# A change to a kernel

A Trainium2 kernel in Tile for eight cores. Each change is traced through the code before it is run; then its result is given, and at the end why.

## The inputs

From the reference program:

~~~python
D_MODEL = 1024
BATCH = 1
SEQ = 1024
DEPTH = 2
N_AB_LAYERS = (DEPTH + 1) // 2
N_C_LAYERS = DEPTH // 2
RG_WIDTH = D_MODEL
RG_BLOCKS = 8
RG_BLOCK_DIM = RG_WIDTH // RG_BLOCKS
RG_CONV = 4
RG_C = 8.0
HG_WIDTH = D_MODEL
HG_HEAD_DIM = 128
HG_HEADS = HG_WIDTH // HG_HEAD_DIM
HG_CHUNK = 64
AB_IN_WIDTH = 2 * RG_WIDTH + 4 * HG_WIDTH
AB_MIX_WIDTH = RG_WIDTH + HG_WIDTH
AB_SPLITS = [RG_WIDTH, 2 * RG_WIDTH, 2 * RG_WIDTH + HG_WIDTH,
             2 * RG_WIDTH + 2 * HG_WIDTH, 2 * RG_WIDTH + 3 * HG_WIDTH]
RW_WIDTH = 2 * D_MODEL
RW_HEAD_DIM = 64
RW_HEADS = RW_WIDTH // RW_HEAD_DIM
RW_LORA = 64
RMS_EPS = 1e-6
GN_EPS = 64e-5
kernel_name = "hybrid_rglru_hgrn2_rwkv7_trunk"
_first_inputs = setup_float32
_narrow_inputs = setup_float32
~~~

The reference program's inputs, by name, type and shape, before any split over the cores:

~~~text
x: bfloat16 [1, 1024, 1024]
ab_norm_g: bfloat16 [1, 1024]
ab_w_in: bfloat16 [1, 1024, 6144]
rg_conv_w: bfloat16 [1, 4, 1024]
rg_conv_b: bfloat16 [1, 1024]
rg_w_a: bfloat16 [1, 8, 128, 128]
rg_b_a: bfloat16 [1, 1024]
rg_w_x: bfloat16 [1, 8, 128, 128]
rg_b_x: bfloat16 [1, 1024]
rg_lambda: bfloat16 [1, 1024]
hg_lb_logits: bfloat16 [2, 1024]
hg_norm_g: bfloat16 [1, 128]
ab_w_out: bfloat16 [1, 2048, 1024]
c_norm_g: bfloat16 [1, 1024]
c_mu: bfloat16 [1, 6, 1024]
c_w_r: bfloat16 [1, 1024, 2048]
c_w_k: bfloat16 [1, 1024, 2048]
c_w_v: bfloat16 [1, 1024, 2048]
c_w_g: bfloat16 [1, 1024, 2048]
c_w0: bfloat16 [1, 2048]
c_w1: bfloat16 [1, 1024, 64]
c_w2: bfloat16 [1, 64, 2048]
c_a0: bfloat16 [1, 2048]
c_a1: bfloat16 [1, 1024, 64]
c_a2: bfloat16 [1, 64, 2048]
c_k_k: bfloat16 [1, 2048]
c_k_a: bfloat16 [1, 2048]
c_r_k: bfloat16 [1, 32, 64]
c_lnx_g: bfloat16 [1, 2048]
c_lnx_b: bfloat16 [1, 2048]
c_w_o: bfloat16 [1, 2048, 1024]
final_g: bfloat16 [1024]
~~~

## The kernel

This version passes the check below. Parts that the changes do not touch are left out, as marked.

~~~python
import math
from contextlib import ExitStack
from concourse import bass, mybir
from concourse import masks as cmasks
BF = mybir.dt.bfloat16
F32 = mybir.dt.float32
AF = mybir.ActivationFunctionType
OP = mybir.AluOpType
G8 = [list(range(8))]
AX = ("core_a", "core_b", "hbm")
W = 130
NEG = -math.exp(-0.5)
def input_shard_spec():
    return {
        "rg_conv_w": (None, None, AX),
        "rg_conv_b": (None, AX),
        "rg_w_a": (None, AX, None, None),
        "rg_b_a": (None, AX),
        "rg_w_x": (None, AX, None, None),
        "rg_b_x": (None, AX),
        "rg_lambda": (None, AX),
        "hg_lb_logits": (None, AX),
# ... lines 23 to 36 left out
PA = [
# ... lines 38 to 45 left out
PB = [
# ... lines 47 to 56 left out
def flat_rows(ap, n):
    nd = len(ap.shape)
    f = ap[tuple(slice(None) for _ in range(nd))].flatten()
    return f.rearrange("(r f) -> r f", r=n)
def kernel(tc, ins, outs):
    nc = tc.nc
    V, S, P, T = nc.vector, nc.scalar, nc.gpsimd, nc.tensor
    pid = nc.partition_id()
    E = mybir.EngineType
    CORE3 = {E.Activation, E.DVE, E.PE, E.Pool}
    def mm(out, lhsT, rhs, start=True, stop=True):
        T.matmul(out, lhsT, rhs, start=start, stop=stop, skip_group_check=True)
    def act(out, in_, func, bias=None, scale=1.0, accum_out=None):
        kw = {}
        if bias is not None:
            kw["bias"] = bias
        if accum_out is not None:
            kw["accum_out"] = accum_out
        S.activation(out, in_, func, scale=scale, **kw)
    def ln_exp():
        S.preload_act_table_set("natural_log_exp_and_others")
    def exp_tanh():
        S.preload_act_table_set("exp_and_others")
    def warm(ps, src, n):
        for _ in range(n):
            mm(ps, ident[:], src)
    def flat(x):
        return x.rearrange("p a b -> p (a b)")
    def blk(x):
        return x.rearrange("p (c t) -> p c t", c=8)
    def blk4(x):
        return x.rearrange("p (c t) -> p c t", c=4)
    def a2a(out, in_, pattern, after=None):
        with tc.collective(replica_groups=G8, shared_outs=[out], sems=1) as cc:
            (recv,) = cc.sems
            inc = cc.remote_dma_broadcast_einops(out, in_, remote_sem=recv, **pattern)
            if after is not None:
                after()
            cc.wait_inc(recv, inc, acquire=[out])
    AG = dict(repeat="R p a f -> S p a R f")
    H = [slice(0, 512), slice(512, 1024)]
    HB = [slice(0, 4), slice(4, 8)]
    st_all = ExitStack()
    with st_all:
# ... lines 101 to 107 left out
        ident = cp.tile([128, 128], BF, name="ident")
        prowA = cp.tile([128, 128], BF, name="prowA")
        prowB = cp.tile([128, 128], BF, name="prowB")
        eps = cp.tile([128, 6], F32, name="eps")
        wrk = [wp.tile([128, 8, 256], BF, name=f"wrk{i}") for i in range(3)]
        wrk.append(wg_.tile([128, 8, 256], BF, name="wrk3"))
        lora1 = wp.tile([128, 8, 128], BF, name="lora1")
        lora2 = wp.tile([128, 256], BF, name="lora2")
        wab = wp.tile([128, 2, 128], BF, name="wab")
        wout = wop.tile([128, 16, 1024], BF, name="wout")
        xown = hp.tile([128, 1024], BF, name="xown")
        xh = hp.tile([8, 1024], BF, name="xh")
        esel = hp.tile([8, W], BF, name="esel")
        ish = hp.tile([128, W], BF, name="ish")
        yg = hp.tile([128, 2, 8, W], BF, name="yg")
        DM = hp.tile([128, 48, 128], BF, name="DM")
        hT = rp.tile([128, 8, W], BF, name="hT")
        lT = rp.tile([128, 8, 128], BF, name="lT")
        xig = rp.tile([128, 8, 128], BF, name="xig")
        GG = [rp.tile([128, 8], F32, name=f"GG{p}") for p in range(2)]
        hc = rp.tile([128, 16], F32, name="hc")
        m2 = cp.tile([128, 256], BF, name="m2")
        mL = cp.tile([128, 128], BF, name="mL")
        ones = cp.tile([128, 128], BF, name="ones")
        obd = cp.tile([128, 128], BF, name="obd")
        obdh = cp.tile([128, 128], BF, name="obdh")
        cbd = cp.tile([128, 128], BF, name="cbd")
        bdm = cp.tile([128, 2, 128], BF, name="bdm")
        esrc = cp.tile([8, 9], BF, name="esrc")
        PC = {}
# ... lines 138 to 142 left out
        pcols = [cp.tile([128, npar[s_]], F32, name=f"pcol{s_}") for s_ in range(2)]
        def col(name, i=0, n=1):
            s_, o = PC[name]
            return pcols[s_][:, o + i : o + i + n]
        def diag(out, cols, n):
            P.affine_select(
                out=out,
                in_=cols.unsqueeze(2).broadcast_to([128, n, 128]),
                compare_op=OP.is_equal,
                fill=0.0,
                base=0,
                pattern=[[0, n], [-1, 128]],
                channel_multiplier=1,
            )
        lwstk, hpstk = ExitStack(), ExitStack()
        hph = hpstk.enter_context(tc.psum_pool(name="hph", bufs=1))
        with lwstk:
            lw = lwstk.enter_context(tc.sbuf_pool(name="l1w", bufs=1))
            win = [lw.tile([128, 8, 128], BF, name=f"win{j}") for j in range(6)]
            xnT = lw.tile([128, 8, 8, 128], BF, name="xnT")
            def ldw(j):
                nc.sync.dma_start(
                    out=win[j][:],
                    in_=ins["ab_w_in"][0, :, bass.ds(pid * 128 + j * 1024, 128)].rearrange("(k p) f -> p k f", p=128),
                )
# ... lines 168 to 171 left out
            ):
                gbc = xp.tile([128, 1024], BF, name="gbc")
                xn = xp.tile([128, 1024], BF, name="xn")
                xo = xp.tile([128, 8, 128], BF, name="xo")
                nc.sync.dma_start(out=xown[:], in_=ins["x"][0, bass.ds(pid * 128, 128), :])
                nc.sync.dma_start(out=gbc[:], in_=ins["ab_norm_g"][0:1, :].broadcast_to([128, 1024]))
                cmasks.make_identity(nc, ident[:])
                P.memset(prowA[:], 0.0)
                for i, v in enumerate((1e-6, 64e-5, 1.0, 1e-18, -math.log(2.0), 0.0)):
# ... lines 181 to 187 left out
                nc.sync.dma_start(out=wab[:, 0, :], in_=ins["rg_w_a"][0, 0])
                nc.sync.dma_start(out=wab[:, 1, :], in_=ins["rg_w_x"][0, 0])
                P.memset(prowB[:], 0.0)
                P.memset(esrc[:], 0.0)
                P.tensor_copy(esrc[:, 1:9], ident[0:8, 0:8])
                cmasks.make_upper_triangular(nc, m2[:, 0:128], val=1.0, diag=False)
                cmasks.make_upper_triangular(nc, m2[:, 128:256], val=1.0, diag=True)
                P.memset(ones[:], 1.0)
                P.memset(ish[:], 0.0)
                P.tensor_copy(ish[:, 2:W], ident[:])
                P.memset(esel[:], 0.0)
                ss = xp.tile([128, 1], F32, name="ss")
                rs = xp.tile([128, 1], F32, name="rs")
                junk = xp.tile([128, 1024], BF, name="junk")
# ... lines 202 to 204 left out
                tps = [xps.tile([128, 4, 128], BF, name="xps") for _ in range(2)]
# ... lines 206 to 211 left out
                wps = xps.tile([128, 512], F32, name="wps")
                warm(wps[:], gbc[:, 0:512], 12)
                S.copy(xo[:, 0:4], tps[0][:])
                V.tensor_copy(xo[:, 4:8], tps[1][:])
                def later():
                    P.memset(win[1][0:1, 0, 0:1], 0.0)
# ... lines 218 to 220 left out
                for name, n in PB:
                    o = PC[name][1]
                    nc.sync.dma_start(out=prowB[o : o + n, :], in_=flat_rows(ins[name], n))
                nc.sync.dma_start(out=xh[:], in_=ins["x"][0].rearrange("(a b) f -> a b f", b=128)[:, 127, :])
                nc.sync.dma_start(out=esel[:, 1:2], in_=esrc[:, bass.ds(pid, 1)])
# ... lines 226 to 244 left out
            hps = [hph.tile([128, 3, W], F32, name=f"hps{i}") for i in range(3)]
            def hview(d):
                return hps[d // 3][:, d % 3, :]
            def hmix(c):
                for d in range(8):
                    for R_ in range(8):
                        mm(hview(d), wout[:, c * 8 + R_, d * 128 : d * 128 + 128], yg[:, c, R_, :], start=False, stop=(R_ == 7 and c == 1))
# ... lines 252 to 255 left out
            ):
                def pt(shape=None, dt=F32):
                    return pp.tile(shape or [128, 512], dt, name="pp")
# ... lines 259 to 261 left out
                dg = lp.tile([128, 4, 128], BF, name="dg")
                diag(dg[:], col("rg_conv_w", 0, 4), 4)
                sc = lp.tile([128, 16], F32, name="sc")
# ... lines 265 to 281 left out
                def proj(j, n):
                    ps = pt()
                    for k in range(8):
                        mm(ps[:], win[j][:, k, :], flat(xnT[:, k])[:, H[n]], start=(k == 0), stop=(k == 7))
                    return ps
                thf = lp.tile([128, 1024], F32, name="thf")
                for n in range(2):
                    ps = proj(3, n)
                    act(thf[:, H[n]], ps[:], AF.Tanh, scale=0.5)
                lf = lp.tile([128, 1024], F32, name="lf")
                ln_exp()
                act(lf[:], thf[:], AF.Ln, scale=sc[:, 8:9], bias=sc[:, 10:11])
                xa = lp.tile([128, 1028], BF, name="xa")
                P.memset(xa[:, 0:4], 0.0)
                ys = lp.tile([128, 2, 8, W], BF, name="ys")
                P.memset(ys[:, :, :, 0:2], 0.0)
                st = lp.tile([128, 8, 128], BF, name="st")
                P.memset(st[:, 0, :], 0.0)
                kf = lp.tile([128, 1024], F32, name="kf")
                cum = lp.tile([128, 1024], F32, name="cum")
# ... lines 302 to 314 left out
                sga = lp.tile([128, 1024], BF, name="sga")
                sgb = lp.tile([128, 1024], BF, name="sgb")
                def silu(dst, n, ps):
                    sg = lp.tile([128, 512], F32, name="sg", tag="sgrr", bufs=2)
                    act(sg[:], ps[:], AF.Tanh, scale=0.5)
                    V.scalar_tensor_tensor(dst[:, H[n]], sg[:], 1.0, ps[:], OP.add, OP.mult)
                xc = lp.tile([128, 1024], BF, name="xc")
# ... lines 322 to 326 left out
                cumn = lp.tile([128, 8, 128], F32, name="cumn")
                cb = blk(cum[:])
                V.tensor_tensor(cumn[:], cb, cb[:, :, 63:64].broadcast_to([128, 8, 128]), OP.subtract)
                gg = lp.tile([128, 8], F32, name="gg")
# ... lines 331 to 333 left out
                thr = lp.tile([128, 1024], F32, name="thr")
                thi = lp.tile([128, 1024], BF, name="thi")
# ... lines 336 to 342 left out
                ep = lp.tile([128, 8, 128], F32, name="ep")
                en = lp.tile([128, 8, 128], F32, name="en")
                tl = lp.tile([128, 1024], F32, name="tl")
                a = lp.tile([128, 1024], F32, name="a", tag="cum")
                asq = lp.tile([128, 1024], F32, name="asq", tag="lf")
                gx = lp.tile([128, 1024], F32, name="gx", tag="thf")
# ... lines 349 to 353 left out
                ki = lp.tile([128, 8, 128], BF, name="ki")
                ke = lp.tile([128, 7, 128], BF, name="ke")
# ... lines 356 to 358 left out
                qd = lp.tile([128, 8, 128], BF, name="qd")
# ... lines 360 to 367 left out
                vn = lp.tile([128, 8, 128], BF, name="vn")
# ... lines 369 to 375 left out
                ken = lp.tile([128, 7, 128], BF, name="ken")
# ... lines 377 to 381 left out
                sT = lp.tile([128, 8, 128], BF, name="sT")
# ... lines 383 to 389 left out
                hsf = lp.tile([128, 1024], F32, name="hsf", tag="lf")
# ... lines 391 to 415 left out
                rrs = []
                for c4 in range(2):
                    o2 = lp.tile([128, 512], BF, name="o2", bufs=2)
# ... lines 419 to 421 left out
                    rr = lp.tile([128, 512], F32, name="rr", tag="sgrr", bufs=2)
# ... lines 423 to 431 left out
                for d in range(8):
                    ds_ = slice(d * 128, d * 128 + 128)
                    mm(hview(d), xown[:, ds_], ish[:], start=(d % 3 == 0), stop=False)
                    mm(hview(d), xh[:, ds_], esel[:], start=False, stop=False)
                wps = pt()
                warm(wps[:], xnT[:, 0, 0:4, :].rearrange("p a b -> p (a b)"), 8)
                hmix(0)
                warm(wps[:], xnT[:, 0, 0:4, :].rearrange("p a b -> p (a b)"), 6)
        h2stk = ExitStack()
        hq = h2stk.enter_context(tc.sbuf_pool(name="hq", bufs=1, side="right"))
        lo = hq.tile([128, 128], BF, name="lo")
        xi = {i: hq.tile([128, 8, 128], BF, name=f"xi{i}") for i in (2, 1, 4, 0, 3)}
        xi[5] = xig
        vstk, tstk = ExitStack(), ExitStack()
        XV = {}
        with tc.psum_pool(name="ph", bufs=1) as ph, tc.manual_schedule(engines=CORE3):
# ... lines 448 to 455 left out
            sps = ph.tile([128, 256], F32, name="sps")
            h2 = hq.tile([128, 8, W], BF, name="h2")
# ... lines 458 to 461 left out
            for d in range(8):
                mm(sps[:, 0:W], ones[:], h2[:, d, :], start=(d == 0), stop=(d == 7))
            rst = hq.tile([128, W], F32, name="rst")
            rsb = hq.tile([128, W], F32, name="rsb")
            act(rst[:], sps[:, 0:W], AF.Ln, scale=1.0 / 1024, bias=eps[:, 0:1])
            act(rsb[:], rst[:], AF.Exp, scale=-0.5)
            u = hq.tile([128, 8, W], BF, name="u")
            dl = hq.tile([128, 8, 128], BF, name="dl")
# ... lines 470 to 473 left out
            def lerp(i):
                for n in range(2):
                    ps = ph.tile([128, 4, 128], F32, name="lerp", bufs=3)
                    for d4 in range(4):
                        d = 4 * n + d4
                        mm(ps[:, d4, :], ident[:], u[:, d, 2:130], start=(d4 == 0), stop=False)
                        mm(ps[:, d4, :], DM[:, i * 8 + d, :], dl[:, d, :], start=False, stop=True)
                    (S.copy if n == 0 else V.tensor_copy)(xi[i][:, HB[n]], ps[:])
# ... lines 482 to 487 left out
            XV[2] = vpb.tile([128, 8, 8, 128], BF, name="xv2")
# ... lines 489 to 499 left out
            for i in (0, 3, 5):
                lerp(i)
                if i != 5:
                    XV[i] = (vp if i == 3 else vpb).tile([128, 8, 8, 128], BF, name=f"xv{i}")
# ... lines 504 to 511 left out
        XV[5] = vgp.tile([128, 8, 8, 128], BF, name="xv5")
        a2a(XV[5][:], xi[5][:], AG)
        el = st_all.enter_context(tc.sbuf_pool(name="el", bufs=1, side="right", reuse_waits="tile"))
        AR = [el.tile([128, 8, 2, 128], BF, name=f"AR{p}") for p in range(2)]
        NB = [el.tile([128, 8, 128], BF, name=f"NB{p}") for p in range(2)]
        KI = [el.tile([128, 8, 128], BF, name=f"KI{p}") for p in range(2)]
        gate = el.tile([128, 2, 1024], BF, name="gate")
        bonv = el.tile([128, 2, 1024], BF, name="bonv")
        rk = el.tile([128, 2, 1024], BF, name="rk")
        VP = el.tile([128, 8, 2, 3, 64], BF, name="VP")
        V.memset(VP[:, :, :, 1, :], 0.0)
        pstk = ExitStack()
        pp = pstk.enter_context(tc.psum_pool(name="pp2", bufs=8))
        pstk.enter_context(tc.manual_schedule(engines=CORE3))
        def proj2(ps, wi, p, xv, n):
            for k in range(8):
                mm(ps[:], wrk[wi][:, k, p * 128 : p * 128 + 128], flat(xv[:, k])[:, H[n]], start=(k == 0), stop=(k == 7))
        def pt2():
            return pp.tile([128, 512], F32, name="pp2")
        kr = [tp.tile([128, 1024], BF, name=f"kr{p}") for p in range(2)]
        ri = [tp.tile([128, 1024], BF, name=f"ri{p}") for p in range(2)]
        tha = [tp.tile([128, 1024], BF, name=f"tha{p}") for p in range(2)]
        Wp = [tp.tile([128, 8, 129], BF, name=f"Wp{p}") for p in range(2)]
        Wn = [tp.tile([128, 8, 128], BF, name=f"Wn{p}") for p in range(2)]
        sss = {}
        order = [(n, p) for n in range(2) for p in range(2)]
        pend = None
        def ssq(item):
            (n_, p_), ksq_ = item
            ps2 = pt2()
            mm(ps2[:], obd[:], ksq_[:])
            sss[(n_, p_)] = ps2
        def kproj(n, p):
            ps = pt2()
            proj2(ps, 0, p, XV[2], n)
            V.tensor_copy(kr[p][:, H[n]], ps[:])
            ksq = tpb.tile([128, 512], BF, name="ksq", bufs=4)
            act(ksq[:], ps[:], AF.Square, scale=col("c_k_k", p))
            return ((n, p), ksq)
        def rinv(n, p):
            rl = tpb.tile([128, 512], F32, name="rl", bufs=2)
            act(rl[:], sss[(n, p)][:], AF.Ln)
            act(ri[p][:, H[n]], rl[:], AF.Exp, scale=-0.5)
        lTf = flat(lT[:])
        k00 = kproj(0, 0)
        k01 = kproj(0, 1)
        th = []
        for p in range(2):
            t_ = tpb.tile([128, 1024], F32, name="th", tag="thcn", bufs=2)
            for n in range(2):
                ps = pt2()
                mm(ps[:], lora2[0:64, p * 128 : p * 128 + 128], lTf[0:64, H[n]])
                act(t_[:, H[n]], ps[:], AF.Tanh, bias=hc[:, p : p + 1], scale=0.5)
            th.append(t_)
        for p in range(2):
            for n in range(2):
                ps = pt2()
                mm(ps[:], lora2[64:128, p * 128 : p * 128 + 128], lTf[64:128, H[n]])
                act(tha[p][:, H[n]], ps[:], AF.Tanh, bias=hc[:, 2 + p : 3 + p], scale=0.5)
        k10 = kproj(1, 0)
        k11 = kproj(1, 1)
        for k_ in (k00, k01):
            ssq(k_)
        ln_exp()
        wsc = []
        for p in range(2):
            cum = tpb.tile([128, 1025], F32, name="cum")
            V.memset(cum[:, 0:1], 0.0)
            V.tensor_tensor_scan(cum[:, 1:1025], ones[:, 0:1].broadcast_to([128, 1024]), th[p][:], 0.0, OP.add, OP.add)
            cb = blk(cum[:, 0:1024])
            mid = cb[:, :, 64:65]
            cn = tpb.tile([128, 8, 129], F32, name="cn", tag="thcn", bufs=2)
            V.tensor_tensor(cn[:, :, 0:128], cb, mid.broadcast_to([128, 8, 128]), OP.subtract)
            V.tensor_tensor(cn[:, :, 128:129], blk(cum[:, 1:1025])[:, :, 127:128], mid, OP.subtract)
            V.tensor_tensor(GG[p][:, 0:7].unsqueeze(2), cb[:, 1:8, 64:65], cb[:, 0:7, 64:65], OP.subtract)
            act(Wp[p][:], cn[:], AF.Exp, scale=0.5 * NEG)
            act(Wn[p][:], cn[:, :, 1:129], AF.Exp, scale=-0.5 * NEG)
            if p == 0:
                rinv(0, 0)
                rinv(0, 1)
            act(GG[p][:, 0:7], GG[p][:, 0:7], AF.Exp, scale=0.5 * NEG)
        def kpart(n, p):
            hn = H[n]
            d_ = {}
            def f1():
                kk = tp.tile([128, 512], BF, name="kk", bufs=2)
                V.tensor_scalar(kk[:], kr[p][:, hn], col("c_k_k", p), None, OP.mult)
                V.scalar_tensor_tensor(kk[:], ri[p][:, hn], 1e12, kk[:], OP.min, OP.mult)
                d_["kk"] = kk
            def f2():
                kk = d_["kk"]
                nb = tp.tile([128, 512], BF, name="nb", bufs=2)
                V.tensor_scalar(nb[:], tha[p][:, hn], -0.5, -0.5, OP.mult, OP.add)
                V.tensor_tensor(nb[:], nb[:], kk[:], OP.mult)
                V.tensor_tensor(NB[p][:, HB[n]], blk4(nb[:]), Wn[p][:, HB[n]], OP.mult)
                V.tensor_tensor(AR[p][:, HB[n], 0, :], blk4(kk[:]), Wp[p][:, HB[n], 0:128], OP.mult)
            def f3():
                kaf = tp.tile([128, 512], BF, name="kaf", bufs=2)
                V.tensor_scalar(kaf[:], tha[p][:, hn], hc[:, 4 + p : 5 + p], hc[:, 6 + p : 7 + p], OP.mult, OP.add)
                V.tensor_tensor(kaf[:], kr[p][:, hn], kaf[:], OP.mult)
                V.tensor_tensor(KI[p][:, HB[n]], blk4(kaf[:]), Wn[p][:, HB[n]], OP.mult)
                V.tensor_tensor(rk[:, p, hn], rk[:, p, hn], kaf[:], OP.mult)
            return [f1, f2, f3]
        def rpart(n, p):
            ps = pt2()
            proj2(ps, 1, p, XV[0], n)
            V.tensor_tensor(AR[p][:, HB[n], 1, :], blk4(ps[:]), Wp[p][:, HB[n], 1:129], OP.mult)
            act(rk[:, p, H[n]], ps[:], AF.Copy, scale=col("c_r_k", p))
        def vpart(ps, c):
            for j in range(2):
                for k in range(8):
                    mm(ps[:, j, :], XV[3][:, k, c + j, :], wrk[2][:, k, :], start=(j == 0 and k == 0), stop=(k == 7))
            for j in range(2):
                S.copy(VP[:, c + j, :, 0:3:2, :], ps[:, j, :].rearrange("p (a h v) -> p a h v", a=2, h=2))
        for n in range(2):
            for p in range(2):
                rpart(n, p)
                if n == 0:
                    for f in kpart(0, p):
                        f()
            if n == 0:
                for k_ in (k10, k11):
                    ssq(k_)
                rinv(1, 0)
                rinv(1, 1)
        for c in (0, 2):
            vpart(pp.tile([128, 2, 256], F32, name="pp2"), c)
# ... lines 639 to 641 left out
        oT = wo2.tile([128, 2, 8, 128], BF, name="oT")
        yT = wo2.tile([128, 2, 1024], BF, name="yT")
        NPQ = 4
        PQ = [[wo2.tile([128, 2, 2, 128], BF, name=f"PQ{i}{h}") for h in range(2)] for i in range(NPQ)]
# ... lines 646 to 648 left out
        St = wo2.tile([128, 2, 2, 128], BF, name="St")
        P.memset(St[:, 0], 0.0)
        late = {}
        def load_late():
# ... lines 653 to 655 left out
            wo = wo3.tile([128, 16, 1024], BF, name="wo")
# ... lines 657 to 661 left out
            fgb = wo3.tile([128, 1024], BF, name="fgb")
            nc.sync.dma_start(out=fgb[:], in_=ins["final_g"][:].unsqueeze(0).broadcast_to([128, 1024]))
            og = wo3.tile([128, 2, 8, 128], BF, name="og")
# ... lines 665 to 670 left out
        ):
            B = [dict() for _ in range(8)]
# ... lines 673 to 675 left out
            def pick(n):
                ca, cd = 50 + n * 0.84, 65 + n * 1.04
                if load[0] + ca <= load[1] + cd:
                    load[0] += ca
                    return 0
                load[1] += cd
                return 1
            def ev(out, in_, n):
                (S.copy if pick(n) == 0 else V.tensor_copy)(out, in_)
            def dve(n):
                load[1] += 65 + n * 1.04
            def hs(h):
                return slice(h * 64, h * 64 + 64)
            def vwin(c, p, h):
                return VP[:, c, p, h : h + 2, :].rearrange("p a b -> p (a b)")
            def pre(c):
                b = B[c]
                def s12(h, which):
                    def f():
                        key = "M1" if which == 0 else "M2"
                        if key not in b:
                            b[key] = ck.tile([128, 2, 2, 256], BF, name=key, bufs=5)
                        src = NB if which == 0 else KI
                        s = psp.tile([128, 2, 256], F32, name="ps")
                        for p in range(2):
                            mm(s[:, p, :], src[p][hs(h), c, :], AR[p][hs(h), c].rearrange("p a b -> p (a b)"), start=(p == 0))
                        dst = b[key][:, :, h]
                        if pick(512) == 0:
                            S.copy(dst, s[:])
                            P.affine_select(
                                out=dst.rearrange("p a (q t) -> p a q t", q=2),
                                in_=dst.rearrange("p a (q t) -> p a q t", q=2),
                                compare_op=OP.is_ge,
                                fill=0.0,
                                base=-1,
                                pattern=[[0, 2], [1, 2], [1, 128]],
                                channel_multiplier=-1,
                            )
                        else:
                            V.tensor_tensor(dst, s[:], m2b, OP.mult)
                    return f
                def s3(h):
                    def f():
                        if "X" not in b:
                            b["X"] = ck.tile([128, 2, 2, 128], BF, name="X", bufs=5)
                        s = psp.tile([128, 2, 128], F32, name="ps")
                        for p in range(2):
                            mm(s[:, p, :], AR[p][hs(h), c, 0, :], NB[p][hs(h), c, :], start=(p == 0))
                        V.tensor_tensor(b["X"][:, :, h], s[:], mLb, OP.mult)
                        dve(256)
                    return f
                def bkf():
                    b["dg"] = ck.tile([128, 2, 128], BF, name="dg", bufs=5)
                    for p in range(2):
                        P.tensor_scalar(b["dg"][:, p, :], ident[:], GG[p][:, c : c + 1], None, OP.mult)
                    b["BK"] = ck.tile([128, 2, 2, 128], BF, name="BK", bufs=5)
                    s = psp.tile([128, 2, 2, 128], F32, name="ps")
                    for p in range(2):
                        mm(s[:, p, 0, :], NB[p][:, c, :], b["dg"][:, p, :], start=(p == 0))
                        mm(s[:, p, 1, :], KI[p][:, c, :], b["dg"][:, p, :], start=False)
                    ev(b["BK"][:], s[:], 512)
                return [s12(0, 0), s3(0), s12(1, 0), s3(1), s12(0, 1), s12(1, 1)], ([bkf] if c < 7 else [])
            def r0(c):
                b = B[c]
                R = prp.tile([128, 2, 2, 128], F32, name="R")
# ... lines 741 to 747 left out
                Rs = ck.tile([128, 2, 2, 128], BF, name="Rs", bufs=5)
                ev(Rs[:], R[:], 512)
                b["Rs"] = Rs
            def level_a(c, lev):
# ... lines 752 to 754 left out
                if lev < 6:
                    nT = psp.tile([128, 2, 2, 128], F32, name="ps")
# ... lines 757 to 759 left out
                    XTn = ck.tile([128, 2, 2, 128], BF, name="XT", bufs=7)
                    ev(XTn[:], nT[:], 512)
                    if lev < 5:
                        nX = psp.tile([128, 2, 2, 128], F32, name="ps")
# ... lines 764 to 766 left out
                        Xn = ck.tile([128, 2, 2, 128], BF, name="Xn", bufs=7)
# ... lines 768 to 771 left out
            def level_b(c, lev):
# ... lines 773 to 777 left out
                if lev < 6:
                    Rn = ck.tile([128, 2, 2, 128], BF, name="Rs", bufs=5)
# ... lines 780 to 786 left out
            def post(c):
                b = B[c]
                def zf():
                    pq_ = b["PQ"]
                    z = psp.tile([128, 2, 128], F32, name="ps")
                    for p in range(2):
                        for h in range(2):
                            mm(z[:, p, :], pq_[h][:, p, 0, :], b["M1"][:, p, h, 128:256], start=(h == 0), stop=(h == 1))
                    b["Z"] = ck.tile([128, 2, 128], BF, name="Z")
                    for p in range(2):
                        V.tensor_tensor(b["Z"][:, p], z[:, p], AR[p][:, c, 1, :], OP.add)
                        dve(128)
                def mf():
                    pq_ = b["PQ"]
                    mt = psp.tile([128, 2, 128], F32, name="ps")
                    for p in range(2):
                        for h in range(2):
                            mm(mt[:, p, h * 64 : h * 64 + 64], pq_[h][:, p, 0, :], b["BK"][:, p, 0, h * 64 : h * 64 + 64], start=(p == 0 and h == 0), stop=True)
                    b["MT"] = ck.tile([128, 2, 128], BF, name="MT")
                    V.tensor_tensor(b["MT"][:], mt[:], b["dg"][:], OP.add)
                    dve(256)
                def sf():
                    pq_ = b["PQ"]
                    s_ = St[:, c % 2]
                    if c < 7:
                        sn = psp.tile([128, 2, 128], F32, name="ps")
                        for p in range(2):
                            for h in range(2):
                                mm(sn[:, p, hs(h)], b["BK"][:, p, 1, :], VP[:, c, p, 2 * h, :], start=(h == 0), stop=False)
                                mm(sn[:, p, hs(h)], b["BK"][:, p, 0, :], pq_[h][:, p, 1, hs(h)], start=False, stop=False)
                            mm(sn[:, p, :], b["MT"][:, p, :], s_[:, p, :], start=False, stop=True)
                        V.tensor_tensor(St[:, (c + 1) % 2], sn[:], bdm[:], OP.mult)
                        dve(256)
                def yf():
                    pq_ = b["PQ"]
                    s_ = St[:, c % 2]
                    y = psp.tile([128, 2, 128], F32, name="ps")
                    for p in range(2):
                        for h in range(2):
                            mm(y[:, p, :], vwin(c, p, h), b["M2"][:, p, h, 128:256], start=(h == 0), stop=False)
                            mm(y[:, p, :], pq_[h][:, p, 1, :], b["M1"][:, p, h, 128:256], start=False, stop=False)
                        mm(y[:, p, :], s_[:, p, :], b["Z"][:, p, :], start=False, stop=True)
                    ev(yT[:, :, c * 128 : c * 128 + 128], y[:], 256)
                return ([mf, zf, sf, yf]) if c < 7 else [zf, yf]
            def gpart(p, n):
                d_ = {}
                def f(j):
                    def g_():
                        if j == 0:
                            d_["ps"] = psp.tile([128, 512], F32, name="ps")
                        ps = d_["ps"]
                        for k in range(2 * j, 2 * j + 2):
                            mm(ps[:], wrk[3][:, k, p * 128 : p * 128 + 128], flat(XV[5][:, k])[:, H[n]], start=(k == 0), stop=(k == 7))
                        if j == 3:
                            sg = ck.tile([128, 512], F32, name="sg", bufs=2)
                            act(sg[:], ps[:], AF.Tanh, scale=0.5)
                            load[0] += 478
                            V.scalar_tensor_tensor(gate[:, p, H[n]], sg[:], 1.0, ps[:], OP.add, OP.mult)
                            dve(512)
                    return g_
                return [f(j) for j in range(4)]
            def bonus(p, n):
                d_ = {}
                def fa():
                    vt_ps = psp.tile([128, 4, 128], F32, name="ps")
                    for c4 in range(4):
                        c = 4 * n + c4
                        mm(vt_ps[:, c4, :], vwin(c, p, 0), ident[:], start=(c4 == 0), stop=False)
                        mm(vt_ps[:, c4, :], vwin(c, p, 1), ident[:], start=False, stop=True)
                    d_["vt"] = ck.tile([128, 512], BF, name="vt", bufs=2)
                    ev(d_["vt"][:], flat(vt_ps[:]), 512)
                def fb():
                    ps2 = psp.tile([128, 512], F32, name="ps")
                    mm(ps2[:], obdh[:], rk[:, p, H[n]])
                    V.tensor_tensor(bonv[:, p, H[n]], ps2[:], d_["vt"][:], OP.mult)
                    dve(512)
                return [fa, fb]
            def gn(c0, nc_):
# ... lines 865 to 867 left out
                def fa():
                    yc = psp.tile([128, 2, w_], F32, name="ps")
                    for p in range(2):
                        mm(yc[:, p, :], cbd[:], yT[:, p, sl], start=(p == 0))
                    y2 = ck.tile([128, 2, w_], BF, name="y2", bufs=2)
                    act(y2[:], yc[:], AF.Square)
                    load[0] += 478
                    d_.update(yc=yc, y2=y2)
                def fb():
                    vs = psp.tile([128, 2 * w_], F32, name="ps")
                    mm(vs[:], obd[:], flat(d_["y2"][:]))
                    rl = ck.tile([128, 2, w_], F32, name="rlg", bufs=1)
                    act(flat(rl[:]), vs[:], AF.Ln, scale=1.0 / 64, bias=eps[:, 1:2])
                    act(rl[:], rl[:], AF.Exp, scale=-0.5)
                    load[0] += 1000
                    yn = ck.tile([128, 2, w_], BF, name="yn", bufs=1)
                    V.tensor_tensor(yn[:], d_["yc"][:], rl[:], OP.mult)
                    dve(512)
                    d_["yn"] = yn
                def fc():
                    yn = d_["yn"]
                    for p in range(2):
                        V.tensor_scalar(yn[:, p], yn[:, p], hc[:, 8 + p : 9 + p], hc[:, 10 + p : 11 + p], OP.mult, OP.add)
                    V.tensor_tensor(yn[:], yn[:], bonv[:, :, sl], OP.add)
                    V.tensor_tensor(oT[:, :, c0 : c0 + nc_, :], yn[:].rearrange("p a (b c) -> p a b c", b=nc_), gate[:, :, sl].rearrange("p a (b c) -> p a b c", b=nc_), OP.mult)
                    load[1] += 1200
                return [fa, fb, fc]
            start = [(7 * c) // 3 for c in range(8)]
            queue = []
            def put(fs_, step):
                queue.extend((step * 6, f) for f in fs_)
            pres = [pre(c) for c in range(8)]
            for f in pres[0][0] + pres[1][0]:
                f()
            for c in (4, 6):
                vpart(psp.tile([128, 2, 256], F32, name="ps"), c)
            put(pres[0][1], start[2] - 1)
            put(pres[2][0], start[2] - 1)
            put(kpart(1, 0), start[3])
            put(pres[1][1], start[3] - 1)
            put(pres[3][0], start[3] - 1)
            put(kpart(1, 1), start[4] - 2)
            put(pres[2][1] + pres[4][0], start[4] - 1)
            put(pres[3][1] + pres[5][0], start[5] - 1)
# ... lines 912 to 918 left out
            def pop(pos):
                n_, cnt, best = 0, 0, 0
                for dl_, _ in queue:
                    cnt += 1
                    left = max(1, dl_ - pos)
                    best = max(best, -(-cnt // left))
                for _ in range(best):
                    if queue:
                        queue.pop(0)[1]()
# ... lines 928 to 955 left out
        ):
            fo = [po.tile([128, 512], F32, name=f"fo{n}") for n in range(2)]
            fs = fp.tile([128, 2], F32, name="fs")
            mine = fp.tile([128, 1024], BF, name="mine")
# ... lines 960 to 962 left out
            wps = po.tile([128, 512], F32, name="wps")
            warm(wps[:], wo[:, 0, 0:512], 10)
            for n in range(2):
# ... lines 966 to 968 left out
                jk = fp.tile([128, 512], BF, name="jk", bufs=2)
                act(jk[:], fo[n][:], AF.Square, accum_out=fs[:, n : n + 1])
            f1 = fp.tile([128, 1], F32, name="f1")
            V.tensor_tensor(f1[:], fs[:, 0:1], fs[:, 1:2], OP.add)
            f2 = fp.tile([128, 1], F32, name="f2")
# ... lines 974 to 977 left out
            fin_ = fp.tile([128, 8, 1024], BF, name="fin_")
# ... lines 979 to 981 left out
~~~

## The check

Each version is built for the chip and then run in the instruction-level simulator with its race detector on. The run must end, and the outputs must be finite and agree with the reference within bounds. A version can fail by a data race, a semaphore race, a deadlock, NaN or inf, wrong values, a read of memory that it has not written, or a refusal by the build. The simulator fills memory that was never written with NaN and refuses most reads of bytes that still belong to an earlier tile. Tile gives a tile its slot at its first write; tiles of one tag take their slots in the order in which the code first writes them, while other ready work may be reordered; a deadlock over slots is found when the kernel is built.

## Change 1, to the kernel above

~~~diff
--- before.py
+++ after.py
@@ -176,6 +176,9 @@
                 nc.sync.dma_start(out=xown[:], in_=ins["x"][0, bass.ds(pid * 128, 128), :])
                 nc.sync.dma_start(out=gbc[:], in_=ins["ab_norm_g"][0:1, :].broadcast_to([128, 1024]))
                 cmasks.make_identity(nc, ident[:])
+                P.memset(esrc[:], 0.0)
+                P.tensor_copy(esrc[:, 1:9], ident[0:8, 0:8])
+                P.memset(esel[:], 0.0)
                 P.memset(prowA[:], 0.0)
                 for i, v in enumerate((1e-6, 64e-5, 1.0, 1e-18, -math.log(2.0), 0.0)):
                     P.memset(eps[:, i : i + 1], v)
@@ -185,17 +188,16 @@
                     P.dma_start(out=prowA[o : o + n, :], in_=flat_rows(ins[name], n))
                 ldw(3)
                 ldw(0)
+                nc.sync.dma_start(out=xh[:], in_=ins["x"][0].rearrange("(a b) f -> a b f", b=128)[:, 127, :])
+                nc.sync.dma_start(out=esel[:, 1:2], in_=esrc[:, bass.ds(pid, 1)])
                 nc.sync.dma_start(out=wab[:, 0, :], in_=ins["rg_w_a"][0, 0])
                 nc.sync.dma_start(out=wab[:, 1, :], in_=ins["rg_w_x"][0, 0])
                 P.memset(prowB[:], 0.0)
-                P.memset(esrc[:], 0.0)
-                P.tensor_copy(esrc[:, 1:9], ident[0:8, 0:8])
                 cmasks.make_upper_triangular(nc, m2[:, 0:128], val=1.0, diag=False)
                 cmasks.make_upper_triangular(nc, m2[:, 128:256], val=1.0, diag=True)
                 P.memset(ones[:], 1.0)
                 P.memset(ish[:], 0.0)
                 P.tensor_copy(ish[:, 2:W], ident[:])
-                P.memset(esel[:], 0.0)
                 ss = xp.tile([128, 1], F32, name="ss")
                 rs = xp.tile([128, 1], F32, name="rs")
                 junk = xp.tile([128, 1024], BF, name="junk")
@@ -210,7 +212,7 @@
                         kk_ = n * 4 + k
                         T.transpose(tps[n][:, k, :], xn[:, kk_ * 128 : kk_ * 128 + 128], ident[:])
                 wps = xps.tile([128, 512], F32, name="wps")
-                warm(wps[:], gbc[:, 0:512], 12)
+                warm(wps[:], gbc[:, 0:512], 8)
                 S.copy(xo[:, 0:4], tps[0][:])
                 V.tensor_copy(xo[:, 4:8], tps[1][:])
                 def later():
@@ -221,8 +223,6 @@
                 for name, n in PB:
                     o = PC[name][1]
                     nc.sync.dma_start(out=prowB[o : o + n, :], in_=flat_rows(ins[name], n))
-                nc.sync.dma_start(out=xh[:], in_=ins["x"][0].rearrange("(a b) f -> a b f", b=128)[:, 127, :])
-                nc.sync.dma_start(out=esel[:, 1:2], in_=esrc[:, bass.ds(pid, 1)])
                 for k in range(4):
                     nc.sync.dma_start(
                         out=wout[:, 4 * k : 4 * k + 4, :],
@@ -284,6 +284,10 @@
                     for k in range(8):
                         mm(ps[:], win[j][:, k, :], flat(xnT[:, k])[:, H[n]], start=(k == 0), stop=(k == 7))
                     return ps
+                for d in range(8):
+                    ds_ = slice(d * 128, d * 128 + 128)
+                    mm(hview(d), xown[:, ds_], ish[:], start=(d % 3 == 0), stop=False)
+                    mm(hview(d), xh[:, ds_], esel[:], start=False, stop=False)
                 thf = lp.tile([128, 1024], F32, name="thf")
                 for n in range(2):
                     ps = proj(3, n)
@@ -413,6 +417,8 @@
                         mm(ps[:, c, :], st[:, cc, :], qd[:, cc, :], start=False, stop=True)
                     ops.append(ps)
                 ln_exp()
+                wps = pt()
+                warm(wps[:], flat(xnT[:, 0])[:, 0:512], 9)
                 rrs = []
                 for c4 in range(2):
                     o2 = lp.tile([128, 512], BF, name="o2", bufs=2)
@@ -429,14 +435,7 @@
                     V.tensor_tensor(ys[:, 1, c4 * 4 : c4 * 4 + 4, 2:W], ops[c4][:], rr[:].rearrange("p (a b) -> p a b", a=4), OP.mult)
                 V.tensor_copy(ys[:, 1, 1:8, 1:2], ys[:, 1, 0:7, W - 1 : W])
                 a2a(yg[:, 1], ys[:, 1], dict(rearrange="R p S f -> S p R f"))
-                for d in range(8):
-                    ds_ = slice(d * 128, d * 128 + 128)
-                    mm(hview(d), xown[:, ds_], ish[:], start=(d % 3 == 0), stop=False)
-                    mm(hview(d), xh[:, ds_], esel[:], start=False, stop=False)
-                wps = pt()
-                warm(wps[:], xnT[:, 0, 0:4, :].rearrange("p a b -> p (a b)"), 8)
                 hmix(0)
-                warm(wps[:], xnT[:, 0, 0:4, :].rearrange("p a b -> p (a b)"), 6)
         h2stk = ExitStack()
         hq = h2stk.enter_context(tc.sbuf_pool(name="hq", bufs=1, side="right"))
         lo = hq.tile([128, 128], BF, name="lo")
@@ -461,6 +460,8 @@
                 act(h2[:, 3 * i : 3 * i + nd, :], hps[i][:, 0:nd], AF.Square)
             for d in range(8):
                 mm(sps[:, 0:W], ones[:], h2[:, d, :], start=(d == 0), stop=(d == 7))
+            wps2 = ph.tile([128, 4, 128], F32, name="lerp", bufs=3)
+            warm(flat(wps2[:]), wout[:, 0, 0:512], 10)
             rst = hq.tile([128, W], F32, name="rst")
             rsb = hq.tile([128, W], F32, name="rsb")
             act(rst[:], sps[:, 0:W], AF.Ln, scale=1.0 / 1024, bias=eps[:, 0:1])
@@ -516,8 +517,8 @@
         NB = [el.tile([128, 8, 128], BF, name=f"NB{p}") for p in range(2)]
         KI = [el.tile([128, 8, 128], BF, name=f"KI{p}") for p in range(2)]
         gate = el.tile([128, 2, 1024], BF, name="gate")
-        bonv = el.tile([128, 2, 1024], BF, name="bonv")
         rk = el.tile([128, 2, 1024], BF, name="rk")
+        bonv = rk
         VP = el.tile([128, 8, 2, 3, 64], BF, name="VP")
         V.memset(VP[:, :, :, 1, :], 0.0)
         pstk = ExitStack()
@@ -544,7 +545,7 @@
         def kproj(n, p):
             ps = pt2()
             proj2(ps, 0, p, XV[2], n)
-            V.tensor_copy(kr[p][:, H[n]], ps[:])
+            S.copy(kr[p][:, H[n]], ps[:])
             ksq = tpb.tile([128, 512], BF, name="ksq", bufs=4)
             act(ksq[:], ps[:], AF.Square, scale=col("c_k_k", p))
             return ((n, p), ksq)
@@ -557,39 +558,52 @@
         k01 = kproj(0, 1)
         th = []
         for p in range(2):
-            t_ = tpb.tile([128, 1024], F32, name="th", tag="thcn", bufs=2)
+            t_ = tp.tile([128, 1025], F32, name="th", bufs=2)
+            V.memset(t_[:, 0:1], 0.0)
             for n in range(2):
                 ps = pt2()
                 mm(ps[:], lora2[0:64, p * 128 : p * 128 + 128], lTf[0:64, H[n]])
-                act(t_[:, H[n]], ps[:], AF.Tanh, bias=hc[:, p : p + 1], scale=0.5)
+                act(t_[:, 1 + 512 * n : 513 + 512 * n], ps[:], AF.Tanh, bias=hc[:, p : p + 1], scale=0.5)
             th.append(t_)
         for p in range(2):
             for n in range(2):
                 ps = pt2()
                 mm(ps[:], lora2[64:128, p * 128 : p * 128 + 128], lTf[64:128, H[n]])
                 act(tha[p][:, H[n]], ps[:], AF.Tanh, bias=hc[:, 2 + p : 3 + p], scale=0.5)
+        def wpart(n, p):
+            cum = th[p]
+            o_ = 512 * n
+            V.tensor_tensor_scan(
+                cum[:, o_ + 1 : o_ + 513],
+                ones[:, 0:1].broadcast_to([128, 512]),
+                cum[:, o_ + 1 : o_ + 513],
+                0.0 if n == 0 else cum[:, 512:513],
+                OP.add,
+                OP.add,
+            )
+            cb = blk4(cum[:, o_ : o_ + 512])
+            mid = cb[:, :, 64:65]
+            cn = tp.tile([128, 4, 129], F32, name="cn", bufs=2)
+            V.tensor_tensor(cn[:, :, 0:128], cb, mid.broadcast_to([128, 4, 128]), OP.subtract)
+            V.tensor_tensor(cn[:, :, 128:129], blk4(cum[:, o_ + 1 : o_ + 513])[:, :, 127:128], mid, OP.subtract)
+            ca = blk(cum[:, 0:1024])
+            g_ = slice(0, 3) if n == 0 else slice(3, 7)
+            g1 = slice(1, 4) if n == 0 else slice(4, 8)
+            V.tensor_tensor(GG[p][:, g_].unsqueeze(2), ca[:, g1, 64:65], ca[:, g_, 64:65], OP.subtract)
+            act(Wp[p][:, HB[n]], cn[:], AF.Exp, scale=0.5 * NEG)
+            act(Wn[p][:, HB[n]], cn[:, :, 1:129], AF.Exp, scale=-0.5 * NEG)
+            act(GG[p][:, g_], GG[p][:, g_], AF.Exp, scale=0.5 * NEG)
         k10 = kproj(1, 0)
         k11 = kproj(1, 1)
-        for k_ in (k00, k01):
+        for k_ in (k00, k01, k10, k11):
             ssq(k_)
         ln_exp()
-        wsc = []
-        for p in range(2):
-            cum = tpb.tile([128, 1025], F32, name="cum")
-            V.memset(cum[:, 0:1], 0.0)
-            V.tensor_tensor_scan(cum[:, 1:1025], ones[:, 0:1].broadcast_to([128, 1024]), th[p][:], 0.0, OP.add, OP.add)
-            cb = blk(cum[:, 0:1024])
-            mid = cb[:, :, 64:65]
-            cn = tpb.tile([128, 8, 129], F32, name="cn", tag="thcn", bufs=2)
-            V.tensor_tensor(cn[:, :, 0:128], cb, mid.broadcast_to([128, 8, 128]), OP.subtract)
-            V.tensor_tensor(cn[:, :, 128:129], blk(cum[:, 1:1025])[:, :, 127:128], mid, OP.subtract)
-            V.tensor_tensor(GG[p][:, 0:7].unsqueeze(2), cb[:, 1:8, 64:65], cb[:, 0:7, 64:65], OP.subtract)
-            act(Wp[p][:], cn[:], AF.Exp, scale=0.5 * NEG)
-            act(Wn[p][:], cn[:, :, 1:129], AF.Exp, scale=-0.5 * NEG)
-            if p == 0:
-                rinv(0, 0)
-                rinv(0, 1)
-            act(GG[p][:, 0:7], GG[p][:, 0:7], AF.Exp, scale=0.5 * NEG)
+        rinv(0, 0)
+        wpart(0, 0)
+        rinv(0, 1)
+        wpart(0, 1)
+        rinv(1, 0)
+        rinv(1, 1)
         def kpart(n, p):
             hn = H[n]
             d_ = {}
@@ -612,8 +626,7 @@
                 V.tensor_tensor(KI[p][:, HB[n]], blk4(kaf[:]), Wn[p][:, HB[n]], OP.mult)
                 V.tensor_tensor(rk[:, p, hn], rk[:, p, hn], kaf[:], OP.mult)
             return [f1, f2, f3]
-        def rpart(n, p):
-            ps = pt2()
+        def rpart(ps, n, p):
             proj2(ps, 1, p, XV[0], n)
             V.tensor_tensor(AR[p][:, HB[n], 1, :], blk4(ps[:]), Wp[p][:, HB[n], 1:129], OP.mult)
             act(rk[:, p, H[n]], ps[:], AF.Copy, scale=col("c_r_k", p))
@@ -623,17 +636,20 @@
                     mm(ps[:, j, :], XV[3][:, k, c + j, :], wrk[2][:, k, :], start=(j == 0 and k == 0), stop=(k == 7))
             for j in range(2):
                 S.copy(VP[:, c + j, :, 0:3:2, :], ps[:, j, :].rearrange("p (a h v) -> p a h v", a=2, h=2))
-        for n in range(2):
-            for p in range(2):
-                rpart(n, p)
-                if n == 0:
-                    for f in kpart(0, p):
-                        f()
-            if n == 0:
-                for k_ in (k10, k11):
-                    ssq(k_)
-                rinv(1, 0)
-                rinv(1, 1)
+        for p in range(2):
+            rpart(pt2(), 0, p)
+            for f in kpart(0, p):
+                f()
+        r1 = tp.tile([128, 2, 512], F32, name="r1")
+        for p in range(2):
+            ps = pt2()
+            proj2(ps, 1, p, XV[0], 1)
+            S.copy(r1[:, p, :], ps[:])
+        def rlate(p):
+            def f():
+                V.tensor_tensor(AR[p][:, 4:8, 1, :], blk4(r1[:, p, :]), Wp[p][:, 4:8, 1:129], OP.mult)
+                V.tensor_scalar(rk[:, p, 512:1024], r1[:, p, :], col("c_r_k", p), None, OP.mult)
+            return f
         for c in (0, 2):
             vpart(pp.tile([128, 2, 256], F32, name="pp2"), c)
         pstk.close()
@@ -641,7 +657,7 @@
         wo2 = st_all.enter_context(tc.sbuf_pool(name="wo2", bufs=1, side="right"))
         oT = wo2.tile([128, 2, 8, 128], BF, name="oT")
         yT = wo2.tile([128, 2, 1024], BF, name="yT")
-        NPQ = 4
+        NPQ = 3
         PQ = [[wo2.tile([128, 2, 2, 128], BF, name=f"PQ{i}{h}") for h in range(2)] for i in range(NPQ)]
         for i in range(NPQ):
             for h in range(2):
@@ -717,7 +733,7 @@
                 def s3(h):
                     def f():
                         if "X" not in b:
-                            b["X"] = ck.tile([128, 2, 2, 128], BF, name="X", bufs=5)
+                            b["X"] = ck.tile([128, 2, 2, 128], BF, name="X", bufs=3)
                         s = psp.tile([128, 2, 128], F32, name="ps")
                         for p in range(2):
                             mm(s[:, p, :], AR[p][hs(h), c, 0, :], NB[p][hs(h), c, :], start=(p == 0))
@@ -757,14 +773,14 @@
                     for p in range(2):
                         for h in range(2):
                             mm(nT[:, p, h, :], Xc[:, p, h, :], xt_[:, p, h, :])
-                    XTn = ck.tile([128, 2, 2, 128], BF, name="XT", bufs=7)
+                    XTn = ck.tile([128, 2, 2, 128], BF, name="XT", bufs=6)
                     ev(XTn[:], nT[:], 512)
                     if lev < 5:
                         nX = psp.tile([128, 2, 2, 128], F32, name="ps")
                         for p in range(2):
                             for h in range(2):
                                 mm(nX[:, p, h, :], xt_[:, p, h, :], Xc[:, p, h, :])
-                        Xn = ck.tile([128, 2, 2, 128], BF, name="Xn", bufs=7)
+                        Xn = ck.tile([128, 2, 2, 128], BF, name="Xn", bufs=5)
                         ev(Xn[:], nX[:], 512)
                         b["Xc"] = Xn
                     b["XT"] = XTn
@@ -838,7 +854,7 @@
                         for k in range(2 * j, 2 * j + 2):
                             mm(ps[:], wrk[3][:, k, p * 128 : p * 128 + 128], flat(XV[5][:, k])[:, H[n]], start=(k == 0), stop=(k == 7))
                         if j == 3:
-                            sg = ck.tile([128, 512], F32, name="sg", bufs=2)
+                            sg = ck.tile([128, 512], F32, name="sg", bufs=1)
                             act(sg[:], ps[:], AF.Tanh, scale=0.5)
                             load[0] += 478
                             V.scalar_tensor_tensor(gate[:, p, H[n]], sg[:], 1.0, ps[:], OP.add, OP.mult)
@@ -853,7 +869,7 @@
                         c = 4 * n + c4
                         mm(vt_ps[:, c4, :], vwin(c, p, 0), ident[:], start=(c4 == 0), stop=False)
                         mm(vt_ps[:, c4, :], vwin(c, p, 1), ident[:], start=False, stop=True)
-                    d_["vt"] = ck.tile([128, 512], BF, name="vt", bufs=2)
+                    d_["vt"] = ck.tile([128, 512], BF, name="vt", bufs=1)
                     ev(d_["vt"][:], flat(vt_ps[:]), 512)
                 def fb():
                     ps2 = psp.tile([128, 512], F32, name="ps")
@@ -869,7 +885,7 @@
                     yc = psp.tile([128, 2, w_], F32, name="ps")
                     for p in range(2):
                         mm(yc[:, p, :], cbd[:], yT[:, p, sl], start=(p == 0))
-                    y2 = ck.tile([128, 2, w_], BF, name="y2", bufs=2)
+                    y2 = ck.tile([128, 2, w_], BF, name="y2", bufs=1)
                     act(y2[:], yc[:], AF.Square)
                     load[0] += 478
                     d_.update(yc=yc, y2=y2)
@@ -899,16 +915,29 @@
             pres = [pre(c) for c in range(8)]
             for f in pres[0][0] + pres[1][0]:
                 f()
-            for c in (4, 6):
-                vpart(psp.tile([128, 2, 256], F32, name="ps"), c)
-            put(pres[0][1], start[2] - 1)
+            def wl_(p):
+                return lambda: wpart(1, p)
+            def vlate(c):
+                d_ = {}
+                def f(j):
+                    def g_():
+                        if j == 0:
+                            d_["ps"] = psp.tile([128, 2, 256], F32, name="ps")
+                        ps = d_["ps"]
+                        for k in range(4 * (j % 2), 4 * (j % 2) + 4):
+                            mm(ps[:, j // 2, :], XV[3][:, k, c + j // 2, :], wrk[2][:, k, :], start=(j == 0 and k == 0), stop=(k == 7))
+                        if j == 3:
+                            for i in range(2):
+                                S.copy(VP[:, c + i, :, 0:3:2, :], ps[:, i, :].rearrange("p (a h v) -> p a h v", a=2, h=2))
+                                load[0] += 264
+                    return g_
+                return [f(j) for j in range(4)]
             put(pres[2][0], start[2] - 1)
+            put([wl_(0), wl_(1), rlate(0), rlate(1)], start[3] - 1)
             put(kpart(1, 0), start[3])
-            put(pres[1][1], start[3] - 1)
-            put(pres[3][0], start[3] - 1)
-            put(kpart(1, 1), start[4] - 2)
-            put(pres[2][1] + pres[4][0], start[4] - 1)
-            put(pres[3][1] + pres[5][0], start[5] - 1)
+            put(pres[0][1] + pres[3][0] + pres[1][1], start[3] - 1)
+            put(vlate(4) + kpart(1, 1) + pres[4][0] + pres[2][1], start[4] - 1)
+            put(vlate(6) + pres[5][0] + pres[3][1], start[5] - 1)
             put([load_late, exp_tanh] + gpart(0, 0) + gpart(1, 0) + gpart(0, 1) + gpart(1, 1) + [ln_exp], start[6] - 1)
             put(pres[4][1] + pres[6][0], start[6] - 1)
             put(bonus(0, 0) + bonus(1, 0) + pres[5][1], start[7] - 1)
~~~

### Trace

1. Hunks in order.
   - Preamble: `esrc` and `esel` fills move earlier on gpsimd. The `xh` and `esel` DMAs move earlier on sync. `warm` goes from 12 to 8.
   - Layer 1: the 16 seeding matmuls into `hps` move before `thf`. Warm-up `wps = pt()` moves before `rrs`.
   - Layer 2: a new `lerp` tile `wps2` is warmed from `wout`.
   - `bonv = rk`.
   - `kr` copy moves to ScalarE.
   - `th` becomes [128,1025] in `tp` and is scanned in place by `wpart(n, p)`, half at a time. All four `ssq`/`rinv` run up front.
   - `rpart` takes `ps`. The n=1 half is parked in `r1` and finished by `rlate`.
   - `NPQ` 4 to 3, `X` 5 to 3, `XT` 7 to 6, `Xn` 7 to 5; `sg`, `vt`, `y2` 2 to 1.
   - The queue is reordered; `vlate` replaces two late `vpart` calls.

2. Preamble order. `P.tensor_copy(esrc[:, 1:9], ident[0:8, 0:8])` follows `make_identity` and the memset of `esrc`. `P.memset(esel[:], 0.0)` comes before the DMA into `esel[:, 1:2]`. For pid 0 the source is column 0, zero; for pid 7 it is column 7, the row-6 unit vector. Sync waits on early gpsimd work there, and none of those gpsimd lines waits on the moved DMAs. No cycle.

3. Do the early `hps` matmuls survive until `hmix`? `start=(d % 3 == 0)` clears a bank at d=0, 3 and 6. The PSUM page of the Trainium skill says such a matmul clears the written bits of its whole bank in the quadrants it writes, and a matmul without the flag overwrites where the bit is clear. So d=1 and d=2 overwrite, then `xh` adds. `hps` has its own pool, `hph`, and no later printed line restarts these banks before `hmix`, which uses `start=False`. `xown`, `xh`, `esel` and `ish` are all written in the earlier block. The sums hold.

4. Warm-ups. `flat(xnT[:, 0])[:, 0:512]` is 512 columns, one bank. Two `ops` tiles are held while `wps` is written; `wps` has no reader and is released after its matmuls. `wps2` is 4×128 fp32, 2048 bytes, also one bank, of three `lerp` slots. It reads `wout[:, 0, 0:512]`, which `hmix` also reads. Where pool `wop` closes is left out, so nothing printed shows that tile as released.

5. In-place scan. With data0 = 1 and two adds, each step gives state + 1 + th, as before. n=0: `cum[:, 0:1]` is memset to 0, output 1..512, initial 0.0. n=1: output 513..1024, initial `cum[:, 512:513]`, the last value of the first half. The raw tanh at 513..1024 is untouched until then. The output coincides exactly with data1, so each element is read before its own slot is written. The initial is an fp32 [128,1] operand outside the output; the Vector page names a pointer scalar for this instruction. All operands start at partition 0.

6. Indices. n=0, local c=3: `mid` is position 448, and `cn[:, :, 128:129]` takes position 512; both are scanned. `GG` n=0 fills 0..2 from positions 64, 192, 320, 448. n=1 fills 3..6 from 448..960. Column 7 is unused since `bkf` exists only for c<7. `Wp` and `Wn` halves go to `HB[n]`, shapes [128,4,129] and [128,4,128]. These agree with the old full-width code.

7. PSUM in the projection part. Four `ssq` results are held together in eight `pp2` slots; `ksq` has four buffers for four tiles. All four `rinv` run before `rpart(pt2(), 0, p)`. The early `S.copy` and Square need no logarithm table, and later `Exp` runs under `ln_exp`. No slot cycle.

8. `r1` and `rlate`: ScalarE writes `r1[:, p, :]` from PSUM. `rlate(p)` later writes `AR[p][:, 4:8, 1, :]` and `rk[:, p, 512:1024]`, with `Wp[:, 4:8]` from `wpart(1, p)`. Queue order: `wl_(0), wl_(1), rlate(0), rlate(1)`, then `kpart(1,0)`, then `kpart(1,1)`, then `pres[4][0]`. `f3` multiplies `rk` after `rlate` fills it, and chunk 4 reads `AR` and `NB` after both.

9. Is `bonv = rk` destructive? `bonus.fb` runs `mm(ps2[:], obdh[:], rk[:, p, H[n]])`, then VectorE writes that same slice from `ps2`. The write depends on the matmul that read it. For n=0, `kpart(1, …)` touches only the other half. No printed line reads the original `rk` slice afterwards.

10. Queue deadlines. `start` is 0,2,4,7,9,11,14,16. `pop` pops each prefix by its deadline.
   - Prefix counts: 6 by 18, 21 by 36, 35 by 48, 46 by 60.
   - `bkf(0)` is therefore done before step 6; `mf` of chunk 0 needs the PQ of its level 6, no earlier than step 6 if levels advance one per step.
   - `vlate(4)` is done by position 48, before step 9, where chunk 4 starts. `vlate(6)` is done by 60, before step 14.
   - `load_late` still follows every `tp`, `XV[3]` and `wrk[2]` user in the queue. What it closes is left out, but nothing new lands behind it.

11. `vlate`: j=0 does k 0..3 of the first 256 columns, j=1 k 4..7, j=2 and j=3 the second. Only j=0, k=0 starts; the second half finds cleared bits. Copies come at j=3 only. One `ps` slot stays held over four pops, as `gpart` also holds one, and the two do not overlap.

12. Do the smaller tags stall?
   - `X`: X(3) is about item 16 and needs X(0) free, plausibly after `level_a(0, 0)` in step 0. X(6) is about item 68 and needs X(3) free, at about step 7, position 42. At near one pop per position it comes later than that.
   - `XT`: at most three chunks overlap under this start list; three old plus three new is six, which equals the count. `Xn`: two levels' worth is not held if `level_a` alone reads it. `level_a` is partly left out.
   - `M1`/`M2` keep five: M1(5) was item 28 and is now item 40, so its wait on chunk 0 is met later than before.
   - `sg`, `vt`: each written then read before the next in the printed order. `y2` likewise if `gn` calls are queued whole; those puts are left out.
   - PQ with three: chunks 0 and 3 start 7 steps apart. The indexing line is left out.

13. Space. `tp` grows by 8256 + 4160 + 4096 = 16512 bytes, each tile padded to 32 bytes. In the projection phase `tpb` loses 8256 + 4128 and `bonv` 4096, 16480 in all, so 32 more. In the main phase savings are 4096 (`bonv`), 2048 (PQ), 2048 (`X`), 1024 (`XT`), 2048 (`Xn`), 2048 (`sg`), 1024 (`vt`), and 1024 (`y2` if `w_` is 256): 15360, a net growth near 1 KiB. The absolute total cannot be formed from the printed lines.

14. Weighing. No certain fault was found. The remaining risks are tight slots (a build-time deadlock in `XT` or `y2`) and about 1 KiB of space. The riskiest new access is the in-place scan seeded by `cum[:, 512:513]`; it closes because `wpart(0, p)` writes column 512 before `wl_(p)` is queued. The forecast is that the version passes.

Verdict before the run: it passes the check (chance of passing: 75 in 100).

### Result

The version passed the check.

## Why change 1 passed

A near version read memory that it had not written, or went out of bounds:

~~~text
concourse.bass_interp.WorkerFailure: Worker process crashed during simulation: 1 (exit code 1), 2 (exit code 1), 3 (exit code 1), 4 (exit code 1), 5 (exit code 1), 6 (exit code 1), 7 (exit code 1), 8 (exit code 1)
Worker 1 raised RuntimeError: Attempt to read data for sbuf tensor esrc_150 (id: 37) accessed memory that's uninitialized
(The other workers' errors are in this exception's `raised`, and on stderr.)
~~~

From that version to this one:

~~~diff
--- before.py
+++ after.py
@@ -177,4 +177,7 @@
                 nc.sync.dma_start(out=gbc[:], in_=ins["ab_norm_g"][0:1, :].broadcast_to([128, 1024]))
                 cmasks.make_identity(nc, ident[:])
+                P.memset(esrc[:], 0.0)
+                P.tensor_copy(esrc[:, 1:9], ident[0:8, 0:8])
+                P.memset(esel[:], 0.0)
                 P.memset(prowA[:], 0.0)
                 for i, v in enumerate((1e-6, 64e-5, 1.0, 1e-18, -math.log(2.0), 0.0)):
@@ -191,6 +194,4 @@
                 nc.sync.dma_start(out=wab[:, 1, :], in_=ins["rg_w_x"][0, 0])
                 P.memset(prowB[:], 0.0)
-                P.memset(esrc[:], 0.0)
-                P.tensor_copy(esrc[:, 1:9], ident[0:8, 0:8])
                 cmasks.make_upper_triangular(nc, m2[:, 0:128], val=1.0, diag=False)
                 cmasks.make_upper_triangular(nc, m2[:, 128:256], val=1.0, diag=True)
@@ -198,5 +199,4 @@
                 P.memset(ish[:], 0.0)
                 P.tensor_copy(ish[:, 2:W], ident[:])
-                P.memset(esel[:], 0.0)
                 ss = xp.tile([128, 1], F32, name="ss")
                 rs = xp.tile([128, 1], F32, name="rs")
~~~

Moving the `xh` and `esel` DMAs up to just after `ldw(0)` is where this could most easily have broken. `nc.sync.dma_start(out=esel[:, 1:2], in_=esrc[:, bass.ds(pid, 1)])` reads a tile that gpsimd has to fill first. In this version `P.memset(esrc[:], 0.0)` and `P.tensor_copy(esrc[:, 1:9], ident[0:8, 0:8])` stand right after `make_identity`, ahead of that DMA. Tile derives read-after-write dependencies from the order in which the code issues accesses, so the DMA waits for both.

The near version kept those two fills after `P.memset(prowB[:], 0.0)`, behind the moved DMA. No earlier write existed to wait for, and the message says so: tensor `esrc_150` "accessed memory that's uninitialized". The deciding rule, that a read needs a writer earlier in the code, follows from the code with Tile's tracking and is confirmed by the message.

The moved `P.memset(esel[:], 0.0)` guards a second point. Left late, it would follow the DMA and clear column 1, dropping the halo row brought in by `xh` (not run; the first fault stops the run). In the kernel before the change the DMAs stood after the `PB` loop, below all three fills, which protected them.

On a chip. No chip run of this version is shown, and a pass in the simulator leaves that open.

The trace in hindsight. Step 2 decided it: it places the `esrc` memset and copy, and the `esel` memset, before the moved DMA. It closed this briefly, and step 14 ranked the in-place scan as riskier.

One step is false. Step 12 says "M1(5) was item 28"; the old queue gives 1+6+3+1+6+3+7+1 = 28 items before `pres[5][0]`, so it was item 29. The new item 40 is right.

The pass settles, for this build, the doubts over `X`, `XT`, `Xn`, `y2`, three PQ sets and space. Steps 10 and 12 rested on guesses about left-out level and scheduling lines, and step 13 on pool settings not printed.

To carry over. When a DMA is moved earlier in a Tile kernel, check that every fill of its source, and any clearing of its destination, still stands before it in the code; Tile can only order it after writes already issued.
